# A change to a kernel

A Trainium2 kernel in Tile. Each change is traced through the code before it is run; then its result is given, and at the end why.

## The inputs

From the reference program:

~~~python
D_MODEL = 1024
BATCH = 1
SEQ = 512
DEPTH = 1
D_RNN = 1024
RNN_BLOCKS = 4
RNN_BW = D_RNN // RNN_BLOCKS
CONV_W = 4
LRU_C = 8.0
ATT_GROUPS = ((128, 1), (512, 4), (2048, 16))
N_GROUPS = len(ATT_GROUPS)
ATT_HEADS = 8
ATT_HEAD_DIM = 64
ATT_W = ATT_HEADS * ATT_HEAD_DIM
ATT_BLOCK = 128
OFF_XR = 0
OFF_YR = OFF_XR + D_RNN
OFF_Q = OFF_YR + D_RNN
OFF_K = OFF_Q + N_GROUPS * ATT_W
OFF_V = OFF_K + N_GROUPS * ATT_W
OFF_GA = OFF_V + N_GROUPS * ATT_W
OFF_GB = OFF_GA + D_MODEL
N_IN = OFF_GB + D_MODEL
N_EXPERTS = 32
TOP_K = 4
D_FF = D_MODEL
SWIGLU_ALPHA = 1.702
SWIGLU_LIMIT = 7.0
MOE_BLOCK = 128
PLE_DIM = 256
ALPHA = (2.0 * DEPTH) ** 0.25
BETA = (8.0 * DEPTH) ** -0.25
LN_EPS = 1e-5
kernel_name = 'hybrid_rglru_dilated_attn_moe_deepnorm'
_first_inputs = setup_inputs
_narrow_inputs = setup_inputs
~~~

The reference program's inputs, by name, type and shape:

~~~text
x: float32 [1, 512, 1024]
p: float32 [1, 1, 512, 256]
w_in: float32 [1, 1024, 8704]
conv_w: float32 [1, 4, 1024]
conv_b: float32 [1, 1024]
w_rg: float32 [1, 4, 256, 256]
b_rg: float32 [1, 1024]
w_ig: float32 [1, 4, 256, 256]
b_ig: float32 [1, 1024]
lru_lambda: float32 [1, 1024]
w_rnn_out: float32 [1, 1024, 1024]
w_att_out: float32 [1, 512, 1024]
w_out: float32 [1, 1024, 1024]
ln1_g: float32 [1, 1024]
ln1_b: float32 [1, 1024]
w_router: float32 [1, 1024, 32]
b_router: float32 [1, 32]
w_gate: float32 [1, 32, 1024, 1024]
b_gate: float32 [1, 32, 1024]
w_up: float32 [1, 32, 1024, 1024]
b_up: float32 [1, 32, 1024]
w_down: float32 [1, 32, 1024, 1024]
b_down: float32 [1, 32, 1024]
ln2_g: float32 [1, 1024]
ln2_b: float32 [1, 1024]
w_ple: float32 [1, 256, 1024]
w_ple_gate: float32 [1, 1024, 1024]
b_ple_gate: float32 [1, 1024]
ln3_g: float32 [1, 1024]
ln3_b: float32 [1, 1024]
~~~

## The kernel

This version passes the check below. Parts that the changes do not touch are left out, as marked.

~~~python
import math
from collections import deque
from contextlib import ExitStack
import concourse.bass as bass
import concourse.tile as tile
from concourse import mybir
from concourse.masks import make_identity
F32 = mybir.dt.float32
F32R = mybir.dt.float32r
BF16 = mybir.dt.bfloat16
I32 = mybir.dt.int32
U32 = mybir.dt.uint32
AF = mybir.ActivationFunctionType
OP = mybir.AluOpType
AX = mybir.AxisListType
PSUM = bass.MemoryType.PSUM
S = 512
D = 1024
KT = D // 128
R = 4
HEADS = 8
NG = 3
AW = 512
OFF_XR, OFF_YR, OFF_Q, OFF_K, OFF_V, OFF_GA, OFF_GB = 0, 1024, 2048, 3584, 5120, 6656, 7680
E = 32
TOP = 4
PLE = 256
SM = 64
ALPHA = 2.0 ** 0.25
EPS = 1e-5
NEG = -1e30
class InOrder:
    def __init__(self, tc, engine):
        self.tc, self.engine, self.on = tc, engine, False
    def __getattr__(self, name):
        method = getattr(self.engine, name)
        def call(*args, **kw):
            ins = method(*args, **kw)
            return self.tc.keep_in_program_order(ins) if self.on else ins
        return call
class TwoBanks:
    def __init__(self, tiles):
        self.tiles = tiles
    def __getitem__(self, key):
        return self.tiles[key[1].start // 512]
def build(tc, a, out):
    nc = tc.nc
    V, A, T = [InOrder(tc, engine) for engine in (nc.vector, nc.scalar, nc.tensor)]
    G = nc.gpsimd
    w_in = a["w_in"][0]
    def hi_lo(hi, lo, src):
        A.activation(hi, src, AF.Copy)
        V.tensor_tensor(lo, src, hi.bitcast(F32), op=OP.subtract)
    def mm3(ps, lhs, rhs, first, last):
        T.matmul(ps, lhs[0], rhs[0], start=first, stop=False)
        T.matmul(ps, lhs[0], rhs[1], start=False, stop=False)
        T.matmul(ps, lhs[1], rhs[0], start=False, stop=last)
    stacks = []
    def stack():
        stacks.append(ExitStack())
        return stacks[-1]
    top = stack()
    const = top.enter_context(tc.tile_pool(name="const", bufs=1))
    ident = const.tile([128, 128], F32, name="ident")
    make_identity(nc, ident)
    dram = top.enter_context(tc.tile_pool(name="dram", bufs=1, space=bass.MemoryType.DRAM))
    tab = dram.tile([S, D], F32, name="tab")
    gtab = dram.tile([S, E], F32, name="gtab")
    ytok = dram.tile([S * TOP, D], F32, name="ytok")
    stab = dram.tile([E // 2 * (128 + SM), 1], I32, name="stab")
    pled = dram.tile([S, D], F32, name="pled")
    phase1 = stack()
    wp = phase1.enter_context(tc.tile_pool(name="w", bufs=2))
    def w_load(parts, kt=KT):
        n = sum(p.shape[1] for p in parts)
        raw = wp.tile([128, kt, n], F32, name="wraw", bufs=2)
        c = 0
        for p in parts:
            m = p.shape[1]
            nc.sync.dma_start(raw[:, :, c:c + m], p.rearrange("(k p) n -> p k n", p=128))
            c += m
        return raw
    def w_split(raw, into=None):
        _, kt, n = raw.shape
        if into is None:
            into = [wp.tile([128, kt, n], F32R, name=name) for name in ("whi", "wlo")]
        hi, lo = into
        for k in range(0, kt, 4):
            c = slice(k, min(k + 4, kt))
            hi_lo(hi[:, c], lo[:, c], raw[:, c])
        return hi, lo
    def w_unit(parts, kt=KT, into=None):
        return w_split(w_load(parts, kt), into)
    def run_units(units):
        ws = [w_unit(*units[0][:2])]
        for n, (_, _, use) in enumerate(units):
            if n + 1 < len(units):
                ws.append(w_unit(*units[n + 1][:2]))
            use(ws[n])
    bgu = const.tile([128, D], F32R, name="bgu")
    bdn = const.tile([128, D], F32R, name="bdn")
    xt_st = stack()
    xtp = xt_st.enter_context(tc.tile_pool(name="xt", bufs=1))
    xth = xtp.tile([128, KT, S], F32R, name="xth")
    xtl = xtp.tile([128, KT, S], F32R, name="xtl")
    x_v = a["x"][0].rearrange("(r i) d -> i r d", r=R)
    out_v = out[0].rearrange("(r i) d -> i r d", r=R)
    def project(ps, w, m, ks=range(KT)):
        c = slice(m * 128, m * 128 + 128)
        for k in ks:
            mm3(ps, (w[0][:, k, c], w[1][:, k, c]), (xth[:, k], xtl[:, k]), k == 0, k == KT - 1)
    o_st = stack()
    op_ = o_st.enter_context(tc.tile_pool(name="o", bufs=1))
    def o_tile(p, dt=F32):
        return op_.tile([128, S], dt, name=f"o{p}", tag=f"o{p}")
    def gh_tile(n, dt=F32):
        return op_.tile([128, 2, S], dt, name=f"gh{n}", tag=f"gh{n}")
    ot = [o_tile(p) for p in range(4)]
    att = stack()
    ap_ = att.enter_context(tc.tile_pool(name="att", bufs=2))
    mk = att.enter_context(tc.tile_pool(name="mask", bufs=1))
    dr = att.enter_context(tc.tile_pool(name="attd", bufs=2, space=bass.MemoryType.DRAM))
    ps_p = att.enter_context(tc.tile_pool(name="psp", bufs=2, space=PSUM))
    ps_s = att.enter_context(tc.tile_pool(name="pss", bufs=2, space=PSUM))
    ps_t = att.enter_context(tc.tile_pool(name="pst", bufs=2, space=PSUM))
    ps_o = att.enter_context(tc.tile_pool(name="pso", bufs=1, space=PSUM))
    mask0 = mk.tile([128, 256], F32, name="mask0")
    mask12 = mk.tile([128, 2, 128], F32, name="mask12")
    with tc.tile_pool(name="mtmp", bufs=1) as mt:
        di = mt.tile([128, 256], I32, name="di")
        G.iota(di, pattern=[[-1, 256]], base=128, channel_multiplier=1)
        df = mt.tile([128, 256], F32, name="df")
        V.tensor_copy(df, di)
        d4 = mt.tile([128, 128], I32, name="d4")
        V.tensor_scalar(d4, di[:, 128:], 3, None, op0=OP.bitwise_and)
        d4f = mt.tile([128, 128], F32, name="d4f")
        V.tensor_copy(d4f, d4)
        t0 = mt.tile([128, 256], F32, name="t0")
# ... lines 139 to 144 left out
    def blk(n):
        return slice(n * 128, n * 128 + 128)
    def cls(r):
        return slice(r, S, R)
    def qkv_items(p, st):
        def cols(off, g, n=128):
            return w_in[:, off + g * AW + p * 128: off + g * AW + p * 128 + n]
        def to_q(g, ps):
            A.activation(st["q"][:, g], ps, AF.Copy)
        def to_k(g, ps):
            A.activation(st["k"][0:64, g, 0], ps[0:64], AF.Copy)
            V.tensor_copy(st["k"][64:128, g, 1], ps[64:128])
        def qk_item(n, ps=None):
            if n == 0:
                st["q"] = ap_.tile([128, NG, S], F32, name="q")
                st["k"] = ap_.tile([128, NG, 2, S], F32, name="k")
# ... lines 161 to 164 left out
            if ps is None:
                if n % 2 == 0:
                    st["w"] = w_unit([cols(off, g) for off, g, _ in todo[n:n + 2]])
                ps = ps_p.tile([128, S], F32, name="pp")
                project(ps, st["w"], n % (st["w"][0].shape[2] // 128))
            todo[n][2](todo[n][1], ps)
        def v0_item(n):
            if n == 0:
                st["w"] = w_unit([cols(OFF_V, 0, 256)])
                st["v0"] = ap_.tile([128, R, 256], F32, name="v0")
            ps = ps_p.tile([128, 2, 256], F32, name="pp")
            for j in range(2):
                c = blk(n + j)
                for k in range(KT):
                    mm3(ps[:, j], (xth[:, k, c], xtl[:, k, c]), (st["w"][0][:, k], st["w"][1][:, k]),
                        k == 0, k == KT - 1)
            A.activation(st["v0"][:, n:n + 2], ps, AF.Copy)
        def v12_item(classes):
            if classes[0] == 0:
                st["w12"] = [w_unit([cols(OFF_V, g, 256)[half * 512:half * 512 + 512] for g in (1, 2)], 4)
                             for half in range(2)]
                st["v12"] = ap_.tile([128, R, 512], F32, name="v12")
            pss = [ps_p.tile([128, 512], F32, name="pp") for _ in classes]
# ... lines 188 to 200 left out
    def gate_items():
        w = []
        def item(c):
            if c % 2 == 0:
                w.append(w_unit([w_in[:, OFF_YR + c * 128:OFF_YR + c * 128 + 256]]))
            ps = ps_p.tile([128, S], F32, name="pp")
            project(ps, w[-1], c % 2)
            A.activation(gh[c // 2][:, c % 2], ps, AF.Gelu_apprx_tanh)
        return [lambda c=c: item(c) for c in range(KT)]
    def att_a(p, n, st):
        if n == 0:
            st["st"] = ap_.tile([128, 2, R, 4], F32, name="st")
            st["u"] = ap_.tile([128, 2, R, 2, 64], F32, name="u")
# ... lines 214 to 216 left out
        s0 = ps_s.tile([128, 2, 256], F32, name="s")
# ... lines 218 to 220 left out
        s12 = ps_s.tile([128, 2, 256], F32, name="s")
# ... lines 222 to 224 left out
        nm = ap_.tile([128, 2, 2], F32, name="nm")
        for side, (s, mask, c) in enumerate(((s0, mask0, lo), (s12, mask12.rearrange("p a b -> p (a b)"), 0))):
            m = ap_.tile([128, 2, 256], F32, name=f"sm{side}")
# ... lines 228 to 235 left out
        if n == R - 1:
            t = st["other"] = ap_.tile([128, 2, R, 4], F32, name="other")
            d = [dr.tile([S, 4], F32, name=f"d{side}") for side in range(2)]
# ... lines 239 to 244 left out
    def att_b(n, sm):
        pts = []
        for side in range(2):
            bs = range(2) if n or side else (1,)
            tp = ps_t.tile([128, 2, 2, 128], F32, name="pt")
# ... lines 250 to 252 left out
            pt = ap_.tile([128, 2, 2, 128], F32, name=f"pt{side}")
# ... lines 254 to 260 left out
    def att_c(p, n, st, pts):
        o = ps_o.tile([128, 2, 2, 64], F32, name="o")
        v0, v12 = [sts[p - p % 2][key] for key in ("v0", "v12")]
        for h in range(2):
            c = p % 2 * 128 + h * 64
            for b in range(2) if n else (1,):
                T.matmul(o[:, 0, h], pts[0][:, h, b], v0[:, n - 1 + b, c:c + 64], start=b == 0 or n == 0, stop=b == 1)
        for h in range(2):
            for g in range(2):
                c = g * 256 + p % 2 * 128 + h * 64
                T.matmul(o[:, 1, h], pts[1][:, h, g], v12[:, n, c:c + 64], start=g == 0, stop=g == 1)
        A.activation(st["u"][:, :, n], o, AF.Copy)
    def att_d(p, st):
        own, other = st["st"], st["other"]
        top_ = ap_.tile([128, 2, R, 2], F32, name="top")
        V.tensor_tensor(top_, own[..., 0:2], other[..., 0:2], op=OP.max)
        e = ap_.tile([128, 2, 2, R, 2], F32, name="e")
        z = ap_.tile([128, 2, R, 2], F32, name="z")
# ... lines 279 to 288 left out
        oT = ps_o.tile([128, S], F32, name="oT")
# ... lines 290 to 306 left out
    for q in range(4):
        for kk in range(2):
            k = 2 * q + kk
            tp = ps_t.tile([128, S], F32, name="pt")
# ... lines 311 to 313 left out
        if q == 0:
            w = w_split(raw[0])
            ps = ps_p.tile([128, S], F32, name="pp")
# ... lines 317 to 348 left out
    mgp = mg_st.enter_context(tc.tile_pool(name="mg", bufs=1, side="right"))
    def mg_tile(j, c, dt=F32):
        return mgp.tile([128, S], dt, name=f"mg{j}_{c}", tag=f"mg{j}_{c}")
# ... lines 352 to 354 left out
    fp = mid.enter_context(tc.tile_pool(name="mid", bufs=2))
    oth = fp.tile([128, 4, S], F32R, name="oth", bufs=1)
    ghh = fp.tile([128, KT, S], F32R, name="ghh", bufs=1)
    otl, ghl = [], []
    mid_ps = stack()
    ps_p = mid_ps.enter_context(tc.tile_pool(name="psp", bufs=4, space=PSUM))
    ps_g = mid_ps.enter_context(tc.tile_pool(name="psg", bufs=4, space=PSUM))
    rnn = stack()
    r1 = rnn.enter_context(tc.tile_pool(name="rnn1", bufs=1))
    rp = rnn.enter_context(tc.tile_pool(name="rnn", bufs=2))
    pr = r1.tile([64, 128], F32, name="pr")
# ... lines 366 to 368 left out
    tp = ps_g.tile([128, 64], F32, name="pg")
    T.transpose(tp, pr, ident[:64, :64])
    par = r1.tile([128, 8, 8], F32, name="par")
    V.tensor_copy(par.rearrange("p j c -> p (j c)"), tp)
    lam = par[:, 7]
    sp = {n: r1.tile([128, 8], F32, name="sp_" + n) for n in ("z", "d", "w", "w2", "s", "m", "c", "c4")}
# ... lines 375 to 390 left out
    def rnn_in(n, w):
        xc[n] = rp.tile([128, 2, S], F32, name="xc")
        xcs[n] = [rp.tile([128, 2, S], F32R, name=name, bufs=1) for name in ("xch", "xcl")]
        for m in range(2):
            c = 2 * n + m
            ps = ps_p.tile([128, S], F32, name="pp")
            project(ps, w, m)
            xr = rp.tile([128, S + 3], F32, name="xr")
# ... lines 399 to 405 left out
    def rnn_out(n, w):
        r, g, q = [rp.tile([128, 2, S], F32, name="t_" + k, bufs=1) for k in "rgq"]
        for j, (t, row) in enumerate(((g, 6), (r, 5))):
            for m in range(2):
                c = slice(j * 256 + m * 128, j * 256 + m * 128 + 128)
                ps = ps_g.tile([128, S], F32, name="pg")
# ... lines 412 to 434 left out
    def gate(j, u, w):
        for m in range(2):
            ps = ps_p.tile([128, S], F32, name="pp")
            project(ps, w, m)
            A.activation(gates[j][2 * u + m], ps, AF.Sigmoid)
    def cols(w, u):
        return [w[:, u * 256:u * 256 + 256]]
# ... lines 442 to 452 left out
    bt = bt_st.enter_context(tc.tile_pool(name="bt", bufs=1))
    braw = bt.tile([128, 2, D], F32, name="braw")
# ... lines 455 to 467 left out
    lor = bt.tile([128, D], F32R, name="lor")
# ... lines 469 to 473 left out
    zero = bt.tile([128, D], F32, name="zero")
# ... lines 475 to 477 left out
    none = bt.tile([128, stab.shape[0] // 128], I32, name="none")
    G.memset(none, S * TOP)
    G.dma_start(stab.rearrange("(p n) o -> p (n o)", p=128), none)
    def branch(w, u, src, g, after):
        kt = len(src[1])
        for m in range(2):
            c = slice(m * 128, m * 128 + 128)
            ps = ps_p.tile([128, S], F32, name="pp")
            for k in range(kt):
                mm3(ps, (w[0][:, k, c], w[1][:, k, c]), (src[0][:, k], src[1][k]), k == 0, k == kt - 1)
            V.tensor_tensor(g[2 * u + m], g[2 * u + m], ps, op=OP.mult)
            after(2 * u + m)
    def merge(c):
        g = fp.tile([128, S], F32, name="g")
        V.tensor_tensor(g, gates[0][c], gates[1][c], op=OP.add)
        mgh[c], mgl[c] = [mg_tile(j, c, F32R) for j in range(2)]
        hi_lo(mgh[c], mgl[c], g)
    units = []
    for u in range(4):
# ... lines 497 to 506 left out
    w3 = ring.enter_context(tc.tile_pool(name="w3", bufs=1))
    wr_p = ring.enter_context(tc.tile_pool(name="ring", bufs=2))
    mo = stack()
    mp = mo.enter_context(tc.tile_pool(name="moe1", bufs=1))
    slots = {"wraw": (wp, 2), "ring": (wr_p, 4), "ringb": (wr_p, 2)}
    order = deque(["ring"] * 4 + ["ring2"] * 2 + ["wraw"] * 2)
    w_n = [0]
    def w_pair(shape):
        w_n[0] += 1
        pool = w3 if w_n[0] % 3 == 0 else wp
        return [pool.tile(shape, F32R, name=name) for name in ("whi", "wlo")]
    def slot(tag, shape, dt=F32):
        pool, m = slots[tag]
        return pool.tile(shape, dt, name=tag, tag=tag, bufs=m)
    def next_slot(shape):
        order.rotate(-1)
        return slot(order[-1], shape)
    mats, regs = {}, {}
    srcs = {"g": a["w_gate"][0], "u": a["w_up"][0], "d": a["w_down"][0]}
    loads = deque([(0, "g"), (0, "u")])
    for e in range(E):
        loads += [(e + 1, "g"), (e, "d"), (e + 1, "u")] if e < E - 2 else []
    loads += [(E - 1, "g"), (E - 1, "u"), (E - 2, "d")]
    loads = deque((e, k, q) for e, k in loads for q in range(4))
    perm = mp.tile([1, E], I32, name="perm")
    def load_next(n=4):
        for _ in range(min(n, len(loads))):
            e, k, q = loads.popleft()
            t = next_slot([128, 2, D])
            if e and e not in regs:
                regs[e] = nc.values_load(perm[0:1, e:e + 1], engines=[mybir.EngineType.SP], min_val=0, max_val=E - 1,
                                         skip_runtime_bounds_check_because="a permutation of the experts")
            src = srcs[k][bass.ds(regs[e], 1)].rearrange("o (p k) f -> p (o k) f", k=KT) if e else \
                srcs[k][0].rearrange("(p k) f -> p k f", k=KT)
            nc.sync.dma_start(t, src[:, 2 * q:2 * q + 2])
            mats[e, k, q] = t
    x1_st = stack()
    x1p = x1_st.enter_context(tc.tile_pool(name="x1", bufs=1))
    rt = x1_st.enter_context(tc.tile_pool(name="rt", bufs=2))
    acc = mp.tile([128, R, D], F32, name="acc")
    x1 = acc
    epst = mp.tile([128, 1], F32, name="epst")
    V.memset(epst, EPS)
    ps_r = ps_g
    def bcast(ap, shape):
        return ap.to_broadcast(shape)
    def row(src):
        return src.rearrange("(o d) -> o d", o=1)
    def norm(pool, x, st, g, b):
        mv = pool.tile([128, 2], F32, name="mv", bufs=2)
        V.bn_aggr(mv, st)
        rs = pool.tile([128, 1], F32, name="rs", bufs=2)
        A.activation(rs, mv[:, 1:2], AF.Sqrt, bias=epst)
        V.scalar_tensor_tensor(x, x, mv[:, 0:1], g, op0=OP.subtract, op1=OP.mult)
        V.reciprocal(rs, rs)
        V.scalar_tensor_tensor(x, x, rs, b, op0=OP.mult, op1=OP.add)
    ln1 = x1p.tile([128, 2, D], F32, name="ln1")
# ... lines 564 to 567 left out
    st1 = x1p.tile([128, R, 4, 6], F32, name="st1")
    wro = x1p.tile([128, KT, E], F32, name="wro")
    nc.sync.dma_start(wro, a["w_router"][0].rearrange("(p k) e -> p k e", k=KT))
    bro = x1p.tile([E, 1], F32, name="bro")
    nc.sync.dma_start(bro, a["b_router"][0].rearrange("(e o) -> e o", o=1))
    ie = x1p.tile([128, E], F32, name="ie")
    G.iota(ie, pattern=[[1, E]], base=0, channel_multiplier=0, allow_small_or_imprecise_dtypes=True)
    ip = mp.tile([128, 1], F32, name="ip")
    G.iota(ip, pattern=[[0, 1]], base=0, channel_multiplier=1, allow_small_or_imprecise_dtypes=True)
    ip2 = mp.tile([128, 1], F32, name="ip2")
    V.tensor_scalar(ip2, ip, 63.5, -64.0, op0=OP.is_gt, op1=OP.mult)
    V.tensor_tensor(ip2, ip2, ip, op=OP.add)
    two = mp.tile([128, SM], F32, name="two")
    V.tensor_tensor(two, ident[:, 0:SM], ident[:, SM:128], op=OP.add)
    first = mp.tile([128, 1], F32R, name="first")
    V.memset(first.bitcast(F32), 0.0)
    V.memset(first.bitcast(F32)[0:1], 1.0)
    pick = mp.tile([128, E], F32R, name="pick")
    V.memset(pick.bitcast(F32), 0.0)
    pickb = {k: mp.tile([128, E], F32R, name="pick_" + k) for k in "gu"}
    for t in pickb.values():
        V.memset(t.bitcast(F32), 0.0)
    half = x1p.tile([E, E // 2, 2], F32, name="half")
    V.memset(half[:, :, 0], 1.0)
    V.memset(half[:, :, 1], 0.5)
    selb = mp.tile([128, 128], F32R, name="selb")
    V.memset(selb.bitcast(F32)[96:128], 0.0)
    V.memset(selb.bitcast(F32)[96:98], 1.0)
    mT = x1p.tile([E, S], F32, name="mT")
    one = x1p.tile([E, 1], F32, name="one")
    V.memset(one, 1.0)
    eidx = x1p.tile([E, 1], F32, name="eidx")
    V.tensor_scalar(eidx, ip[0:E], 0.25, None, op0=OP.add)
    own = x1p.tile([E, 1], F32, name="own")
    V.scalar_tensor_tensor(own, ident[0:E, 0:1], -1e5, ip[0:E], op0=OP.mult, op1=OP.add)
    gst = mp.tile([96, S], F32R, name="gst")
    cum = mp.tile([128, S], F32R, name="cum")
    V.memset(cum.bitcast(F32), 0.0)
    gd = mp.tile([128, R, E], F32, name="gd")
    ohs = mp.tile([128, R, TOP, E], F32, name="ohs")
    evs = mp.tile([128, R, TOP], F32, name="evs")
    picks = []
    def route(r):
        c = slice(r * 128, r * 128 + 128)
        xt1 = rt.tile([128, KT, 128], F32, name="xt1", bufs=1)
        xv = x1[:, r].rearrange("p (q k) -> p k q", k=KT)
        for j in range(2):
            tp = ps_r.tile([128, 4, 128], F32, name="pg")
            for k in range(4):
                T.transpose(tp[:, k], xv[:, 4 * j + k], ident)
            if j:
                V.tensor_copy(xt1[:, 4 * j:4 * j + 4], tp)
            else:
                A.activation(xt1[:, 4 * j:4 * j + 4], tp, AF.Copy)
        lp = ps_r.tile([E, 128], F32, name="pg")
        for k in range(KT):
            T.matmul(lp, wro[:, k], xt1[:, k], start=k == 0, stop=k == KT - 1)
        lT = rt.tile([E, 128], F32, name="lT")
        A.activation(lT, lp, AF.Identity, bias=bro)
        lq = ps_r.tile([128, E], F32, name="pg")
        T.transpose(lq, lT, ident[:E, :E])
        lg = rt.tile([128, E], F32, name="lg")
        V.tensor_copy(lg, lq)
        v8 = rt.tile([128, 8], F32, name="v8", bufs=R)
        i8 = rt.tile([128, 8], U32, name="i8")
        V.max(v8, lg)
        V.max_index(i8, v8, lg)
        idf = rt.tile([128, TOP], F32, name="idf")
        V.tensor_copy(idf, i8[:, :TOP])
        sh = [128, TOP, E]
        oh = ohs[:, r]
        V.tensor_tensor(oh, bcast(ie[:, None, :], sh), bcast(idf[:, :, None], sh), op=OP.is_equal)
        mm = rt.tile([128, E], F32, name="mm")
        V.tensor_reduce(mm, oh.rearrange("p k e -> p e k"), axis=AX.X, op=OP.add)
        tq = ps_r.tile([E, 128], F32, name="pg")
        T.transpose(tq, mm, ident)
        V.tensor_copy(mT[:, c], tq)
        picks.append(v8)
    def weigh(r):
        v8, oh, ev = picks[r], rt.tile([128, TOP, E], F32, name="oh"), evs[:, r]
        sh = [128, TOP, E]
        nv = rt.tile([128, 1], F32, name="nv")
        V.tensor_scalar(nv, v8[:, 0:1], -1.0, None, op0=OP.mult)
        es = rt.tile([128, 1], F32, name="es")
        A.activation(ev, v8[:, :TOP], AF.Exp, bias=nv, accum_out=es)
        V.reciprocal(es, es)
        V.tensor_scalar(ev, ev, es, None, op0=OP.mult)
        V.tensor_tensor(oh, ohs[:, r], bcast(ev[:, :, None], sh), op=OP.mult)
        V.tensor_reduce(gd[:, r], oh.rearrange("p k e -> p e k"), axis=AX.X, op=OP.add)
        A.dma_start(gtab[r * 128:r * 128 + 128], gd[:, r])
    def small(e):
        return e % 2 == 1
    def on_chip(e):
        return e >= E - 2
    sel, wts, poss = {}, {}, {}
    def index(e, cb):
        T.matmul(cb, bcast(pick[:, e:e + 1] if e else first, [128, 128]), cum, start=True, stop=True)
        pos = mp.tile([128, 1], F32, name="pos", bufs=2)
        V.tensor_scalar(cb, cb, ip2 if small(e) else ip, None, op0=OP.is_le, op1=OP.add, accum_out=pos)
        sel[e] = mp.tile([128, 1], I32, name="idx", bufs=4)
        V.tensor_copy(sel[e], pos)
    def fetch(into, src, idx, n=128):
        G.indirect_dma_start(out=into[:n], out_offset=None, in_=src,
                             in_offset=bass.IndirectOffsetOnAxis(ap=idx[:n], axis=0),
                             bounds_check=src.shape[0] - 1, oob_is_err=False)
    def gather(e):
        idx = sel[e] if e in sel else toks[:, e:e + 1]
        if small(e):
            fetch(xgs, tab, idx, SM)
        else:
            fetch(xg, tab, idx)
        if on_chip(e):
            wtg = mp.tile([128, E], F32, name="wtg", bufs=2)
            G.memset(wtg, 0.0)
            fetch(wtg, gtab, idx)
            wts[e] = wtg
    wo = []
    for u in range(4):
        into = w_pair([128, KT, 256]) if u < 3 else [slot("ring", [128, KT, 256], F32R) for _ in range(2)]
        wo.append(w_unit(cols(a["w_out"][0], u), into=into))
    pw = w_unit([a["w_ple"][0]], kt=2, into=[slot("ringb", [128, 2, D], F32R) for _ in range(2)])
    p4 = slot("wraw", [128, R, PLE])
    nc.sync.dma_start(p4, a["p"][0, 0].rearrange("(r i) c -> i r c", r=R))
    pT = [x1p.tile([128, 2, S], F32R, name=f"pT{j}") for j in range(2)]
    for k in range(2):
        tp = ps_r.tile([128, S], F32, name="pg")
        for r in range(R):
            T.transpose(tp[:, r * 128:r * 128 + 128], p4[:, r, k * 128:k * 128 + 128], ident)
        hi_lo(pT[0][:, k], pT[1][:, k], tp)
    load_next(2)
    for r in range(R):
        t = slice(r * 128, r * 128 + 128)
        for u in range(4):
            c = slice(u * 256, u * 256 + 256)
            ps = ps_p.tile([128, 256], F32, name="pp")
# ... lines 703 to 712 left out
    mr = mr_st.enter_context(tc.tile_pool(name="mr", bufs=2, side="right"))
    slots["ring2"] = (mr, 2)
    xg = mr.tile([128, D], F32, name="xg", bufs=1)
    G.memset(xg, 0.0)
    xgs = mr.tile([128, D], F32, name="xgs", bufs=1)
    G.memset(xgs, 0.0)
    load_next(6)
    for r in range(R - 1):
        weigh(r)
# ... lines 722 to 724 left out
    index(0, ps_r.tile([128, S], F32, name="pg"))
    gather(0)
    def col(name):
        return x1p.tile([E, 1], F32, name=name)
    n_e = cum.bitcast(F32)[0:E, S - 1:S]
    key, keyq, rank, pos_e, t16 = [col(n) for n in ("key", "keyq", "rank", "pos_e", "t16")]
    cap = mp.tile([E, 1], F32, name="cap")
    ones = x1p.tile([E, 128], F32, name="ones")
    V.memset(ones, 1.0)
    V.tensor_scalar(key, n_e, 32.0, own, op0=OP.mult, op1=OP.subtract)
    V.tensor_scalar(keyq, key, 0.25, None, op0=OP.add)
    def across(v, n):
        dg = x1p.tile([E, E], F32, name="dg", bufs=2)
        V.tensor_scalar(dg, ident[:E, :E], v, None, op0=OP.mult)
        ps = ps_r.tile([n, E], F32, name="pg")
        T.matmul(ps, ones[:, 0:n], dg, start=True, stop=True)
        return ps
    jk = x1p.tile([E, E], F32, name="jk")
    V.tensor_scalar(jk, across(key, E), keyq, None, op0=OP.is_gt, op1=OP.add, accum_out=rank)
    V.tensor_scalar(t16, rank, E / 2 - 0.5, None, op0=OP.is_gt)
    V.tensor_scalar(pos_e, t16, float(1 - E), None, op0=OP.mult)
# ... lines 746 to 749 left out
    tq = ps_r.tile([1, E], F32, name="pg")
    T.matmul(tq, eidx, pk, start=True, stop=True)
    V.tensor_copy(perm, tq)
    hv = half.rearrange("e a b -> e (a b)")
# ... lines 754 to 757 left out
    tq = ps_r.tile([1, E], F32, name="pg")
    T.transpose(tq, t16, ident[:E, :E])
    big = mp.tile([1, 1], F32, name="big")
    V.tensor_reduce(big, tq, axis=AX.X, op=OP.max)
    V.tensor_scalar(big, big, 0.0, None, op0=OP.max)
    bigi = mp.tile([1, 1], I32, name="bigi")
    V.tensor_copy(bigi, big)
    rows = mp.tile([128, 3, E], F32, name="rows")
# ... lines 766 to 770 left out
    for r in range(R):
        c = slice(r * 128, r * 128 + 128)
        for j in range(2):
            h = slice(512 * j, 512 * j + 512)
            ps = ps_p.tile([128, 512], F32, name="pp")
# ... lines 776 to 782 left out
    mw = wk_st.enter_context(tc.tile_pool(name="mw", bufs=2))
    ps_g = wk_st.enter_context(tc.tile_pool(name="psg", bufs=1, space=PSUM))
    ps_u = wk_st.enter_context(tc.tile_pool(name="psu", bufs=1, space=PSUM))
    ps_y = wk_st.enter_context(tc.tile_pool(name="psy", bufs=2, space=PSUM))
    ps_t = wk_st.enter_context(tc.tile_pool(name="pst", bufs=1, space=PSUM))
    HS = [slice(0, 512), slice(512, 1024)]
    def numbers(t):
        G.iota(t, pattern=[[1, S]], base=0, channel_multiplier=0, allow_small_or_imprecise_dtypes=True)
        return t
    def turned(src):
        v = src.rearrange("p (q k) -> p k q", k=KT)
        tp = ps_t.tile([128, KT, 128], F32, name="pt")
        for k in range(KT):
            T.transpose(tp[:, k], v[:, k], ident)
        return tp
    def homes(name, n, whole=False):
        pool = mw if n else mr
        return [pool.tile([128, KT, 128], F32 if whole else F32R, name=name + p, bufs=1) for p in ("h" if whole else "hl")]
    def into_homes(into, tp, j):
        c = slice(4 * j, 4 * j + 4)
        if len(into) == 1:
            A.activation(into[0][:, c], tp[:, c], AF.Copy)
        else:
            hi_lo(into[0][:, c], into[1][:, c], tp[:, c])
    def turn(name, src, n, whole=False):
        tp, into = turned(src), homes(name, n, whole)
        for j in range(2):
            into_homes(into, tp, j)
        return into
    def halves(name, src, pool):
        t = pool.tile([128, KT, 128], F32R, name=name, bufs=1)
        hi_lo(t[:, :, 0:SM], t[:, :, SM:], src)
        return [t]
    def fold(ps):
        s = mw.tile([128, KT, 128], F32, name="gs", bufs=1)
        for j, h in enumerate(HS):
            A.activation(s[:, :, j * 64:j * 64 + 64], ps[:, h].rearrange("p (q k) -> p k q", k=KT), AF.Copy)
        def to_psum():
            tp = ps_t.tile([128, KT, SM], F32, name="pt")
            for k in range(KT):
                T.matmul(tp[:, k], s[:, k], two, start=True, stop=True)
            return tp
        return to_psum
    pairs = {}
    to_split = deque(key for e, k in [(0, "g")] + [u for e in range(E - 1) for u in (
        ((e, "u"), (e + 1, "g"), (e, "d")) if e < E - 2 else ((e, "u"), (e + 1, "g"), (e + 1, "u")))]
        for key in [(e, k, q) for q in range(4)])
    pair_at = deque(["wp", "w3", "wp", "ringb"])
    def split_ahead():
        if to_split and to_split[0] == (E - 3, "d", 0) and "ringb" in pair_at:
            pair_at.remove("ringb")
        if not to_split or len(pairs) >= len(pair_at):
            return
        key = to_split.popleft()
        at = pair_at[0]
        pair_at.rotate(-1)
        shape = [128, 2, D]
        if at == "ringb":
            pair = [slot("ringb", shape, F32R) for _ in range(2)]
        else:
            pair = [{"wp": wp, "w3": w3}[at].tile(shape, F32R, name=name) for name in ("whi", "wlo")]
        hi_lo(*pair, mats.pop(key))
        pairs[key] = pair
        load_next(1)
    def products(ps, key, terms, first):
        q = key[2]
        for kk in range(2):
            k = 2 * q + kk
            for n, (x, w) in enumerate(terms):
                for h in HS:
                    T.matmul(ps[:, h], x[:, k], w[:, kk, h], start=first and k == 0 and n == 0,
                             stop=k == KT - 1 and n == len(terms) - 1)
    def terms3(lhs, hi, lo):
        return ((lhs[0], hi), (lhs[0], lo)) + tuple((x, hi) for x in lhs[1:])
    def bias_row(ps, e, kind):
        for h in HS:
            T.matmul(ps[:, h], bcast(pickb[kind][:, e:e + 1], [128, 128]), bgu[:, h], start=True, stop=False)
    def times(ps, lhs, e, k, pre={}, post={}):
        bias = k in "gu"
        if bias:
            bias_row(ps, e, k)
        for q in range(4):
            for task in pre.get(q, ()):
                task()
            split_ahead()
            products(ps, (e, k, q), terms3(lhs, *pairs.pop((e, k, q))), not bias)
            for task in post.get(q, ()):
                task()
    def times_whole(ps, lhs, key, between=None):
        for q in range(4):
            products(ps, (*key, q), ((lhs[0].bitcast(F32), mats.pop((*key, q))),), True)
            load_next(1)
            if between:
                between(q)
    def times_over(ps, lhs, k):
        for q in range(4):
            hi, lo = [slot("ringb", [128, 2, D], F32R) for _ in range(2)]
            for kk, part in enumerate(mats.pop((-1, k, q))):
                hi_lo(hi[:, kk], lo[:, kk], part)
            products(ps, (-1, k, q), terms3(lhs, hi, lo), True)
    C7 = 7.0 / (1.0 + math.exp(-1.702 * 7.0))
    xT, sg, hT, ys, psd, tps, ups = {}, {}, {}, {}, {}, {}, {}
    def x_turn(e):
        tps[e] = turned(xgs if small(e) else xg)
    def x_homes(e, j):
        if j == 0 and on_chip(e):
            wt = mw.tile([128, 1], F32, name="wt")
            junk = mw.tile([128, E], F32, name="oh", bufs=1)
            V.scalar_tensor_tensor(junk, rows[:, 0], float(e), wts[e], op0=OP.is_equal, op1=OP.mult, accum_out=wt)
            wts[e] = wt
            position(e)
        if small(e):
            if j == 0:
                xT[e] = halves("xh", tps.pop(e)[:, :, 0:SM], mw)
        else:
            if j == 0:
                xT[e] = homes("x", 0)
            into_homes(xT[e], tps[e], j)
    def gate_out(e):
        ps = psd.pop((e, "g"))
        if small(e):
            ups[e, "g"] = fold(ps)
            return
        sg[e] = mw.tile([128, D], F32, name="sg", bufs=1)
        for h in HS:
            A.activation(sg[e][:, h], ps[:, h], AF.Gelu_apprx_sigmoid)
    def gate_fold(e):
        tps[e] = ups.pop((e, "g"))()
    def gelu(e):
        sg[e] = mw.tile([128, KT, SM], F32, name="sg", bufs=1)
        A.activation(sg[e], tps.pop(e), AF.Gelu_apprx_sigmoid)
    def up_out(e, j):
        ps, s, h = psd[e, "u"], sg[e], HS[j]
        V.tensor_scalar(ps[:, h], ps[:, h], 8.0, -6.0, op0=OP.min, op1=OP.max)
        V.scalar_tensor_tensor(s[:, h], s[:, h], C7, ps[:, h], op0=OP.min, op1=OP.mult)
    def h_turn(e):
        psd.pop((e, "u"))
        tps[e] = turned(sg.pop(e))
    def h_homes(e, j):
        if j == 0:
            hT[e] = homes("h", 1, e == E - 2)
        into_homes(hT[e], tps[e], j)
    def up_fold(e):
        tps[e] = ups.pop((e, "u"))()
    def up_in(e):
        ups[e, "u"] = fold(psd.pop((e, "u")))
    def up_small(e):
        tp, t = tps.pop(e), sg[e]
        V.tensor_scalar(tp, tp, 8.0, -6.0, op0=OP.min, op1=OP.max)
        V.scalar_tensor_tensor(t, t, C7, tp, op0=OP.min, op1=OP.mult)
    def h_small(e):
        hT[e] = halves("hh", sg.pop(e), mw)
    def store(e, y, n):
        G.indirect_dma_start(out=ytok, out_offset=bass.IndirectOffsetOnAxis(ap=slotn[:n, e:e + 1], axis=0),
                             in_=y, in_offset=None, bounds_check=S * TOP - 1, oob_is_err=False)
    def result(e):
        ps = psd.pop((e, "d"))
        if small(e):
            y, low = [mw.tile([SM, D], F32, name=name, bufs=1) for name in ("yh", "gs")]
# ... lines 942 to 946 left out
        else:
            y = mw.tile([128, D], F32, name="yh", bufs=1)
# ... lines 949 to 951 left out
    def finish(ps, pos, wt, iS, names=("yh", "gs", "xh")):
        yh, yl, put = [mw.tile([128, n], F32R, name=name, bufs=1) for name, n in zip(names, (D, D, S))]
        V.tensor_scalar(put, iS, pos, None, op0=OP.is_equal)
        for h in HS:
            A.activation(yh[:, h], ps[:, h], AF.Copy, scale=wt)
            V.scalar_tensor_tensor(yl[:, h], ps[:, h], wt, yh[:, h].bitcast(F32), op0=OP.mult, op1=OP.subtract)
        return yh, yl, put
    def down_whole(e, between):
        if e == E - 1:
            ps = ps_g.tile([128, D], F32, name="pg")
            names = ("yh", "gs", "xh")
        else:
            ps = TwoBanks([ps_y.tile([128, 512], F32, name="py") for _ in range(2)])
            names = ("hh", "hl", "sg")
        times_whole(ps, hT.pop(e), (e, "d"), between)
        ys[e] = finish(ps, poss[e], wts[e], iS, names)
    def place(ps, e, r, h, first, last):
        yh, yl, put = ys[e]
        c = slice(r * 128, r * 128 + 128)
        T.matmul(ps, put[:, c], yh[:, h], start=first, stop=False)
        T.matmul(ps, put[:, c], yl[:, h], start=False, stop=last)
    got = {}
    def bring(r, k):
        n = r * TOP + k
        if n % 2 == 0:
            got[n // 2] = slot(("ringb", "ring")[n // 2 % 2], [128, 2, D])
            G.dma_start(got[n // 2], ytok.rearrange("(r i k) d -> r i k d", r=R, k=TOP)[r][:, k:k + 2])
    def add(r, k):
        n = r * TOP + k
        V.scalar_tensor_tensor(acc[:, r], got[n // 2][:, n % 2], evs[:, r, k:k + 1], acc[:, r], op0=OP.mult, op1=OP.add)
    srow = mp.tile([128, R * TOP], I32, name="srow")
    rown = mp.tile([128, R * TOP], I32, name="rown")
    G.iota(rown.rearrange("p (r k) -> p r k", r=R), pattern=[[128 * TOP, R], [1, TOP]], base=0, channel_multiplier=TOP)
    slotn = mp.tile([128, E], I32, name="slotn")
    toks = mp.tile([128, E], I32, name="toks")
    def token_rows():
        cT, far, where = [mw.tile([128, R, E], F32, name=name, bufs=1) for name in ("xh", "hl", "hh")]
        yrow = mw.tile([128, R * TOP], F32, name="gpos", bufs=1)
        tq = ps_y.tile([128, R, E], F32, name="py")
# ... lines 991 to 1003 left out
    def fill(n):
        ins = G.indirect_dma_start(out=stab, out_offset=bass.IndirectOffsetOnAxis(ap=srow[:, n:n + 1], axis=0),
                             in_=rown[:, n:n + 1], in_offset=None, bounds_check=stab.shape[0] - 1, oob_is_err=False)
        tc.declare_no_dep(ins.ins, group="fills", reason="no two choices share a slot")
        tc.add_to_no_dep_group("fills", ins.ins)
    def slot_rows():
        v = stab.rearrange("(j c) o -> c (j o)", c=128 + SM)
        pairs_ = slotn.rearrange("p (j t) -> p j t", t=2)
        G.dma_start(pairs_[:, :, 0], v[0:128])
        for rows_ in (slice(0, SM), slice(SM, 128)):
            G.dma_start(pairs_[rows_, :, 1], v[128:])
    def slot_tokens():
        V.tensor_scalar(toks, slotn, 2, None, op0=OP.logical_shift_right)
    def position(e):
        poss[e] = mp.tile([128, 1], F32, name="pos", bufs=2)
        V.tensor_copy(poss[e], toks[:, e:e + 1])
    def turned_gates():
        tq = ps_y.tile([E, S], F32, name="py")
        for r in range(R):
            T.transpose(tq[:, r * 128:r * 128 + 128], gd[:, r], ident)
        A.activation(gst[0:E], tq, AF.Copy)
        A.activation(gst[E:2 * E], tq, AF.Copy)
        V.tensor_tensor(gst[2 * E:3 * E], tq, gst[0:E].bitcast(F32), op=OP.subtract)
    most = nc.values_load(bigi[0:1, 0:1], min_val=0, max_val=S,
                          skip_runtime_bounds_check_because="a count of tokens")
    with tc.If(most > 0):
        cumd = dram.tile([E, S], F32, name="cumd")
        eyed = dram.tile([E, E], F32, name="eyed")
        capd = dram.tile([E, 1], F32, name="capd")
# ... lines 1033 to 1035 left out
        sl, sl0 = [mw.tile([128, 1], F32, name=name, bufs=1) for name in ("sl", "sl0")]
        V.tensor_copy(sl0, ip)
        with tc.For_i(0, (S - SM) // 128 + 1, 1):
            with tc.For_i(0, E, 1) as e:
                de = bass.ds(e, 1)
                cb = mw.tile([128, S], F32, name="hl", bufs=1)
# ... lines 1042 to 1044 left out
                pos = mw.tile([128, 1], F32, name="gpos", bufs=1)
                V.tensor_scalar(cb, cb, sl, None, op0=OP.is_le, op1=OP.add, accum_out=pos)
                idx = mw.tile([128, 1], I32, name="gidx", bufs=1)
                V.tensor_copy(idx, pos)
                fetch(xg, tab, idx)
                wtg = mw.tile([128, E], F32, name="gwtg", bufs=1)
                V.memset(wtg, 0.0)
                fetch(wtg, gtab, idx)
                oh = mw.tile([128, E], F32, name="oh", bufs=1)
                nc.sync.dma_start(oh, eyed[de].to_broadcast([128, E]))
                wt = mw.tile([128, 1], F32, name="gwt", bufs=1)
# ... lines 1056 to 1058 left out
                h = mw.tile([128, D], F32, name="sg", bufs=1)
                for k, bias in (("g", "b_gate"), ("u", "b_up"), ("d", None)):
                    src = srcs[k][de].rearrange("o (p k) f -> p (o k) f", k=KT)
                    for q in range(4):
                        mats[-1, k, q] = [mw.tile([128, D], F32, name=name, bufs=1) for name in ("xh", "gs")]
                        for kk, t in enumerate(mats[-1, k, q]):
                            G.dma_start(t, src[:, 2 * q + kk])
                    ps = {"g": ps_g, "u": ps_u, "d": ps_g}[k].tile([128, D], F32, name={"g": "pg", "u": "pu", "d": "pg"}[k])
                    times_over(ps, lhs, k)
                    if bias:
                        br = mw.tile([128, D], F32, name="yh", bufs=1)
# ... lines 1070 to 1078 left out
                ys[-1] = finish(ps, pos, wt, numbers(mw.tile([128, S], F32, name="hl", bufs=1)))
                for r in range(R):
                    for c in HS:
                        ps = ps_y.tile([128, 512], F32, name="py")
# ... lines 1083 to 1089 left out
    for _ in range(2):
        split_ahead()
# ... lines 1092 to 1094 left out
    index(1, ps_y.tile([128, S], F32, name="py"))
    gather(1)
    split_ahead()
    def direct(e):
        index(e, ps_y.tile([128, S], F32, name="py"))
    def plan(*tasks):
        by = {}
        for q, task, *args in tasks:
            by.setdefault(q, []).append(lambda task=task, args=args: task(*args))
        return by
    def gate_mm(e, pre, post):
        psd[e, "g"] = ps_g.tile([128, D], F32, name="pg")
        times(psd[e, "g"], xT[e], e, "g", pre, post)
    def up_mm(e, pre, post):
        psd[e, "u"] = ps_u.tile([128, D], F32, name="pu")
        times(psd[e, "u"], xT.pop(e), e, "u", pre, post)
    def down_mm(e, pre, post):
        psd[e, "d"] = TwoBanks([ps_y.tile([128, 512], F32, name="py") for _ in range(2)])
        times(psd[e, "d"], hT[e], e, "d", pre, post)
        del hT[e]
    def scale(q):
        V.tensor_scalar(acc[:, q], acc[:, q], ALPHA, None, op0=OP.mult)
    def first_rows():
        for _ in range(2):
            order.remove("ring")
    gate_mm(0, {}, plan((0, direct, 2), (0, gather, 2), (1, token_rows), *[(1, fill, n) for n in range(R * TOP)],
                        (2, direct, 3), (3, turned_gates)))
    gate_out(0)
    for e in range(E - 1):
# ... lines 1124 to 1131 left out
        pre.append((2, x_homes, f, 0))
        if not small(f):
            pre.append((3, x_homes, f, 1))
        post = [t for t in post if len(t) < 3 or t[2] < E]
        if last:
            post += [(q, bring, n // TOP, n % TOP) for q in range(4) for n in (2 * q, 2 * q + 1)]
# ... lines 1138 to 1149 left out
        pre, post = [], []
        if not small(e):
            pre.append((0, h_homes, e, 1))
        pre.append((0, gate_out, f))
        if small(f):
            post.append((1, gate_fold, f))
            pre.append((3, gelu, f))
        if not last:
            down_mm(e, plan(*pre), plan(*post))
        else:
# ... lines 1160 to 1162 left out
    WG = [128, KT, 256]
    wg = []
    wgv = a["w_ple_gate"][0].rearrange("(p k) n -> p k n", k=KT)
    loads += [(E - 1, "d", q) for q in range(4)]
    load_next(2)
    for u in range(4):
        t = w3.tile(WG, F32, name=("whi", "wlo")[u]) if u < 2 else slot("ring2", WG)
        nc.sync.dma_start(t, wgv[:, :, u * 256:u * 256 + 256])
        wg.append(t)
        if u == 1:
            load_next(2)
    def ln_rows(names, tag):
        t = slot(tag, [128, 2, D])
        for j, name in enumerate(names):
            nc.sync.dma_start(t[:, j], bcast(row(a[name][0]), [128, D]))
        return t[:, 0], t[:, 1]
    def rows_of(src, tag):
        got = []
        for r in range(R):
            if r % 2 == 0:
                t = slot(tag, [128, 2, D])
            nc.sync.dma_start(t[:, r % 2], src[r * 128:r * 128 + 128])
            got.append(t[:, r % 2])
        return got
    lns = []
    def wg_split(u):
        if u < 2:
            pair = [wp.tile(WG, F32R, name=name) for name in ("whi", "wlo")]
        elif u == 2:
            pair = [w3.tile(WG, F32R, name=name) for name in ("whi", "wlo")]
        else:
            pair = [slot("wraw", WG, F32R) for _ in range(2)]
        hi_lo(*pair, wg[u])
        wg[u] = pair
    def in_down(q):
        if q == 0:
            up_fold(E - 1)
        if q == 1:
            up_small(E - 1)
            hT[E - 1] = halves("xh", sg.pop(E - 1), mr)
        if q in (1, 2):
            for k in (2 * q - 2, 2 * q - 1):
                add(1, k)
                bring(3, k)
    up_in(E - 1)
    down_whole(E - 2, in_down)
    sums = [ps_u.tile([128, D], F32, name="pu"), TwoBanks([ps_y.tile([128, 512], F32, name="py") for _ in HS])]
    def bias_rows(ps, r, h):
        T.matmul(ps, gst[:, r * 128:r * 128 + 128], bdn[0:96, h], start=True, stop=False)
        place(ps, E - 2, r, h, False, False)
    tiny = mp.tile([128, 1], F32, name="tiny")
    def in_last(q):
        if q < 2:
            for h in HS:
                bias_rows(sums[q][:, h], q, h)
        wg_split(q)
        if q in (1, 2):
            for k in (2 * q - 2, 2 * q - 1):
                add(2, k)
        if q == 1:
            lns.append(ln_rows(("ln2_g", "ln2_b"), "ringb"))
        if q == 2:
            A.activation(tiny, epst, AF.Sqrt)
# ... lines 1226 to 1229 left out
    part = mp.tile([128, 2, R, 2], F32, name="part")
    rest = mp.tile([128, 2, R, 3], F32, name="rest")
    st3 = mp.tile([128, 4, 6], F32, name="st3")
    def place_last(r):
        if r == 2:
            sums.append(ps_g.tile([128, D], F32, name="pg"))
        elif r == 3:
            sums.append(TwoBanks([ps_y.tile([128, 512], F32, name="py") for _ in HS]))
        for h in HS:
            ps = sums[r][:, h]
            if r > 1:
                bias_rows(ps, r, h)
            place(ps, E - 1, r, h, False, True)
    def mean(r, n):
        nm = rest[:, n, r, 0:1]
        V.tensor_tensor(nm, part[:, n, r, 0:1], part[:, n, r, 1:2], op=OP.add)
        V.tensor_scalar(nm, nm, -1.0 / D, None, op0=OP.mult)
    def add_sums(r):
        for j, h in enumerate(HS):
            V.tensor_tensor_reduce(acc[:, r, h], acc[:, r, h], sums[r][:, h], 1.0, 0.0, OP.add, OP.add,
                                   part[:, 0, r, j:j + 1])
        mean(r, 0)
    def norm_a(r, n):
        nm, sq, rs = [rest[:, n, r, j:j + 1] for j in range(3)]
        A.activation(scratch[:, 0], acc[:, r], AF.Square, bias=nm, accum_out=sq)
        V.scalar_tensor_tensor(scratch[:, 1], acc[:, r], nm, lns[n][0], op0=OP.add, op1=OP.mult)
    def norm_b(r, n):
        sq, rs = [rest[:, n, r, j:j + 1] for j in (1, 2)]
        A.activation(rs, sq, AF.Sqrt, scale=1.0 / D, bias=epst)
        V.reciprocal(rs, rs)
        V.scalar_tensor_tensor(acc[:, r], scratch[:, 1], rs, lns[n][1], op0=OP.mult, op1=OP.add)
    def columns(r, u, ps, x):
        hi, lo = wg[u]
        T.matmul(ps, selb[96:128], bdn[96:128, u * 256:u * 256 + 256], start=True, stop=False)
        for k in range(KT):
            mm3(ps, (x[0][:, k], x[1][:, k]), (hi[:, k], lo[:, k]), False, k == KT - 1)
    def embed(r, ps, c, g, **kw):
        A.activation(g[:, c], ps, AF.Sigmoid)
        V.tensor_tensor(g[:, c], g[:, c], plev[r][:, c], op=OP.mult)
        V.scalar_tensor_tensor(acc[:, r, c], acc[:, r, c], ALPHA, g[:, c], op0=OP.mult, op1=OP.add, **kw)
    def embed_block(r):
        g = mw.tile([128, D], F32, name="sg", bufs=1)
        for j, h in enumerate(HS):
            embed(r, pss[r][:, h], h, g, accum_out=part[:, 1, r, j:j + 1])
        mean(r, 1)
        norm_a(r, 1)
# ... lines 1276 to 1288 left out
    for r in range(R - 1):
        pss.append((ps_g if r % 2 else ps_u).tile([128, D], F32, name="pg" if r % 2 else "pu"))
# ... lines 1291 to 1307 left out
    ps4 = [ps_g.tile([128, D], F32, name="pg"), ps_t.tile([128, D], F32, name="pt")]
    ps4 = [ps[:, 0:256] for ps in ps4 + [ps_y.tile([128, 512], F32, name="py") for _ in range(2)]]
    for u in range(4):
        c = slice(u * 256, u * 256 + 256)
        columns(r, u, ps4[u], xs[r])
        if u == 0:
# ... lines 1314 to 1316 left out
            g = mw.tile([128, D], F32, name="sg", bufs=1)
        embed(r, ps4[u], c, g)
        V.bn_stats(st3[:, u], acc[:, r, c])
    mv = mp.tile([128, 2], F32, name="mv", bufs=2)
    rs = mp.tile([128, 1], F32, name="rs", bufs=2)
# ... lines 1322 to 1331 left out
def kernel(**inputs):
# ... lines 1333 to 1337 left out
    for name, value in inputs.items():
        v = np.ascontiguousarray(value)
        arrays[f"in_{name}_dram"] = v
        args[name] = nc.dram_tensor(f"in_{name}_dram", v.shape, mybir.dt.from_np(v.dtype),
                                    kind="ExternalInput").ap()
    out = nc.dram_tensor("out_0_dram", (1, S, D), F32, kind="ExternalOutput").ap()
# ... lines 1344 to 1348 left out
~~~

## The check

Each version is built for the chip and then run in the instruction-level simulator with its race detector on. The run must end, and the outputs must be finite and agree with the reference within bounds. A version can fail by a data race, a semaphore race, a deadlock, NaN or inf, wrong values, a read of memory that it has not written, or a refusal by the build. The simulator fills memory that was never written with NaN and refuses most reads of bytes that still belong to an earlier tile. Tile gives a tile its slot at its first write; tiles of one tag take their slots in the order in which the code first writes them, while other ready work may be reordered; a deadlock over slots is found when the kernel is built.

## Change 1, to the kernel above

~~~diff
--- before.py
+++ after.py
@@ -540,6 +540,27 @@
                 srcs[k][0].rearrange("(p k) f -> p k f", k=KT)
             nc.sync.dma_start(t, src[:, 2 * q:2 * q + 2])
             mats[e, k, q] = t
+    pairs = {}
+    to_split = deque(key for e, k in [(0, "g")] + [u for e in range(E - 1) for u in (
+        ((e, "u"), (e + 1, "g"), (e, "d")) if e < E - 2 else ((e, "u"), (e + 1, "g"), (e + 1, "u")))]
+        for key in [(e, k, q) for q in range(4)])
+    pair_at = deque(["wp", "w3", "wp", "ringb"])
+    def split_ahead():
+        if to_split and to_split[0] == (E - 3, "d", 0) and "ringb" in pair_at:
+            pair_at.remove("ringb")
+        if not to_split or len(pairs) >= len(pair_at):
+            return
+        key = to_split.popleft()
+        at = pair_at[0]
+        pair_at.rotate(-1)
+        shape = [128, 2, D]
+        if at == "ringb":
+            pair = [slot("ringb", shape, F32R) for _ in range(2)]
+        else:
+            pair = [{"wp": wp, "w3": w3}[at].tile(shape, F32R, name=name) for name in ("whi", "wlo")]
+        hi_lo(*pair, mats.pop(key))
+        pairs[key] = pair
+        load_next(1)
     x1_st = stack()
     x1p = x1_st.enter_context(tc.tile_pool(name="x1", bufs=1))
     rt = x1_st.enter_context(tc.tile_pool(name="rt", bufs=2))
@@ -717,6 +738,8 @@
     xgs = mr.tile([128, D], F32, name="xgs", bufs=1)
     G.memset(xgs, 0.0)
     load_next(6)
+    for _ in range(2):
+        split_ahead()
     for r in range(R - 1):
         weigh(r)
     route(R - 1)
@@ -823,27 +846,6 @@
                 T.matmul(tp[:, k], s[:, k], two, start=True, stop=True)
             return tp
         return to_psum
-    pairs = {}
-    to_split = deque(key for e, k in [(0, "g")] + [u for e in range(E - 1) for u in (
-        ((e, "u"), (e + 1, "g"), (e, "d")) if e < E - 2 else ((e, "u"), (e + 1, "g"), (e + 1, "u")))]
-        for key in [(e, k, q) for q in range(4)])
-    pair_at = deque(["wp", "w3", "wp", "ringb"])
-    def split_ahead():
-        if to_split and to_split[0] == (E - 3, "d", 0) and "ringb" in pair_at:
-            pair_at.remove("ringb")
-        if not to_split or len(pairs) >= len(pair_at):
-            return
-        key = to_split.popleft()
-        at = pair_at[0]
-        pair_at.rotate(-1)
-        shape = [128, 2, D]
-        if at == "ringb":
-            pair = [slot("ringb", shape, F32R) for _ in range(2)]
-        else:
-            pair = [{"wp": wp, "w3": w3}[at].tile(shape, F32R, name=name) for name in ("whi", "wlo")]
-        hi_lo(*pair, mats.pop(key))
-        pairs[key] = pair
-        load_next(1)
     def products(ps, key, terms, first):
         q = key[2]
         for kk in range(2):
@@ -1087,8 +1089,7 @@
         gather(0)
     for engine in (V, A, T):
         engine.on = True
-    for _ in range(2):
-        split_ahead()
+    split_ahead()
     x_turn(0)
     for j in range(2):
         x_homes(0, j)
~~~

### Trace

1. The hunks, in order.
   - Hunk 1 defines `pairs`, `to_split`, `pair_at` and `split_ahead` right after `load_next`. They touch tags `whi`/`wlo` in `wp` and `w3`, tag `ringb`, `mats`, and `loads` through `load_next(1)`.
   - Hunk 2 adds two `split_ahead()` calls after `load_next(6)` and before `weigh` and `route(R - 1)`.
   - Hunk 3 removes the old definitions.
   - Hunk 4 replaces the two calls after the `If` block with one. The call after `gather(1)` stays.

2. Do the names resolve at the new definition? `slot`, `mats`, `load_next`, `hi_lo`, `wp`, `w3`, `E`, `D`, `F32R` and `deque` are all bound above it. `slots["ringb"]` exists too. The later users `times` and `products` read `pairs` from the same function scope. Nothing is missing.

3. How many pairs are held before `gate_mm(0)`? Before the change there were 2 + 1 = 3. Now there are 2 + 1 + 1 = 4. The guard `len(pairs) >= len(pair_at)` allows 4, and the places come as wp, w3, wp, ringb. The fourth takes both `ringb` slots, last held by `pw`, whose users belong to the earlier PLE section (partly left out at 776 to 782). The overflow block's `times_over` also takes `ringb` pairs, and its products are written before this call. The count is legal.

4. Are the slots for the two early splits free? `w_pair` counts 1, 2, 3 for `wo[0..2]`, giving wp, wp, w3. Split 1, `(0,"g",0)`, takes the wp slot of `wo[0]`. Split 2, `(0,"g",1)`, takes the w3 slot of `wo[2]`. The readers of `wo` sit in the r loop whose start is printed (703 to 712 left out), written before the new calls. By the printed lines no slot cycle appears.

5. Are the operands of `hi_lo` legal and filled? The sources are `mats[0,"g",0]` and `mats[0,"g",1]`, loaded by `load_next(2)` through `nc.sync.dma_start`. They are F32 [128, 2, 1024] in SBUF, the outputs F32R of the same shape. ScalarE writes hi, VectorE subtracts, as at the former place. Tile orders both after the DMA.

6. What does `load_next(1)` inside the early split load? `loads` begins (0,g) × 4, (0,u) × 4, and the first pass of the loop with e = 0 appends `(1,"g")`, `(0,"d")`, `(1,"u")`. The printed calls pop 2 before the output projection and 6 after it, so 8 in all. That is exactly expert 0's gate and up. For each of them `if e and e not in regs` is false, and the static source `srcs[k][0]` is used.

7. The first early `split_ahead()` therefore pops the ninth entry, `(1,"g",0)`. Here e = 1 and `regs` is empty, so `regs[1] = nc.values_load(perm[0:1, 1:2], engines=[SP], ...)` is traced at this point. The second early split pops `(1,"g",1)` and reuses `regs[1]`.

8. Who writes `perm` before that? It is made by `perm = mp.tile([1, E], I32, name="perm")`, with no memset printed. Its writer is `V.tensor_copy(perm, tq)`, after `T.matmul(tq, eidx, pk, start=True, stop=True)`. That chain needs `rank`, `key` and `n_e`, the last column of `cum`, which follow `route(R - 1)` and `index(0, ...)`. All of it is written after the new calls. Could dependency tracking push the load behind that copy? No: dependencies follow the order in which accesses are traced, so a read traced first becomes at most something the later write must wait for. At the old place the ninth load came after the `If` block, when `perm` was written.

9. Could a left-out line write `perm` earlier? The gaps between its creation and the new calls are 564 to 567 (around `ln1`) and 703 to 712 (output projection and norm). The permutation's inputs do not exist at either point, since token counts need all four `route` calls. The printed lines show a single writer, and it is later.

10. What follows from the early read? SP takes a register from bytes of `perm` that nothing has filled, or from a tile that has no slot yet because it has had no first write. That register is then the expert index in `bass.ds(regs[e], 1)`. `skip_runtime_bounds_check_because` drops the run-time check of the loaded value. Even if the read were allowed, expert 1's weights would come from an arbitrary row or out of bounds. The unwritten read is met first.

11. Remaining places. The single later split takes wp, the slot of `wo[1]`, and loads `(1,"g",2)`. With `engine.on` not yet set at the early calls, those two splits merely lack program-order pinning, which data dependencies cover.

12. Weighing: slots, shapes and names hold. One fault is certain on every schedule: `values_load(perm...)` is traced before the only write of `perm`. The forecast is a read of never-written memory, with a refusal at build over the same read as the less likely form.

Verdict before the run: it reads memory that it has not written, or goes out of bounds (chance of passing: 3 in 100).

### Result

The version read memory that it had not written, or went out of bounds.

~~~text
RuntimeError: Attempt to read data for sbuf tensor perm_4069 (id: 383) accessed memory that's potentially conflicting with
  - ghh_2489 (line 357, 
~~~

## Trying a fix

Steps 7, 8 and 10 found it: the early `load_next(1)` reads `perm` before `V.tensor_copy(perm, tq)`. The message's perm_4069 (id: 383) is that tile; ghh_2489, line 357, the earlier owner of its bytes. The message is cut there.

~~~diff
--- before.py
+++ after.py
@@ -546,5 +546,5 @@
         for key in [(e, k, q) for q in range(4)])
     pair_at = deque(["wp", "w3", "wp", "ringb"])
-    def split_ahead():
+    def split_ahead(loads_after=1):
         if to_split and to_split[0] == (E - 3, "d", 0) and "ringb" in pair_at:
             pair_at.remove("ringb")
@@ -561,5 +561,5 @@
         hi_lo(*pair, mats.pop(key))
         pairs[key] = pair
-        load_next(1)
+        load_next(loads_after)
     x1_st = stack()
     x1p = x1_st.enter_context(tc.tile_pool(name="x1", bufs=1))
@@ -740,5 +740,5 @@
     load_next(6)
     for _ in range(2):
-        split_ahead()
+        split_ahead(0)
     for r in range(R - 1):
         weigh(r)
@@ -1090,4 +1090,5 @@
     for engine in (V, A, T):
         engine.on = True
+    load_next(2)
     split_ahead()
     x_turn(0)
~~~

Both early splits stay but load nothing, so `regs[1]` is read after the `If` block, when `perm` is written. `load_next(2)` then supplies the two deferred loads into `ring` slots whose splits are already written. Four pairs stand before `gate_mm(0)`; its first `split_ahead` returns, and from the second quarter the counts match the passing version. Pairs held across the `If` use `wp` and `w3`, while its printed code uses `ringb`. Left-out lines are the main remaining risk. Chance of passing: 86 in 100.

The patched version passed the check.

The patched version passed the simulator's check; it was not run on a chip. The patch cures the order: both early splits stay, and expert 1's first two loads are traced after the write of `perm`. It gives up starting those two loads with the early splits, and leaves them after the `If` block. No hunk was tested alone. The forecast's doubt over left-out lines did not show in this run.

## Why change 1 failed

The printed check decides it: the simulator refuses most reads of bytes that still belong to an earlier tile, this one of `perm` included. Tile draws dependencies in traced order, so a read traced first waits for no later write. Before the change, `split_ahead` first ran after the copy into `perm`, and that order protected the index.

A chip would be harmed (not run). The code caches the stale value in `regs[1]` and, by `skip_runtime_bounds_check_because`, drops the run-time check of the loaded value. The weights of expert 1 would come from an arbitrary index. The Trainium skill's page "Debugging Trainium Hangs" lists DMAs on invalid addresses as a cause of aborts.

The trace in hindsight. Steps 6 to 8 decided it, and they hold.

Step 12's "a read of never-written memory" is right for the tile `perm`, which had no write yet, and false for its bytes, which still belonged to `ghh`. Step 10 left open which form the bad read takes; the message settles it. Step 11 is false in "The single later split": two remain, one after the `If` and one after `gather(1)`, as step 3 counted. Step 2 is false in naming `products` as a reader of `pairs`: it takes `terms`, and `times` pops from `pairs`. Step 3 is false in "last held by `pw`": `times_over` in the `If` block takes the `ringb` slots after `pw`, as the same step goes on to say. The slips of steps 2, 3 and 11 do not touch the fault.

Steps 3, 4 and 9 leaned on left-out lines. The patched version keeps the early splits and was built, so the slot doubt of step 4 is closed.

To carry over. When a helper that also prefetches is called earlier, count its queue to the first item that needs a computed index, and check that the index tile's write is traced before the call that pops that item.
